# A change to a kernel

A Trainium2 kernel in Tile for eight cores. Each change is traced through the code before it is run; then its result is given, and at the end why.

## The inputs

From the reference program:

~~~python
D_MODEL = 2048
BATCH = 1
SEQ = 256
DEPTH = 2
N_A_LAYERS = DEPTH // 2
N_B_LAYERS = DEPTH - N_A_LAYERS
CONV_WIDTH = 31
CONV_DIM = D_MODEL
HEAD_DIM = 128
N_HEADS = D_MODEL // HEAD_DIM
ATTN_DIM = N_HEADS * HEAD_DIM
DILATED_GROUPS = ((128, 1), (512, 4), (2048, 16))
N_GROUPS = len(DILATED_GROUPS)
BLOCK = 128
N_BUCKETS = 32
MAX_EXACT = N_BUCKETS // 2
MAX_DISTANCE = 2048
EPS = 1e-6
kernel_name = "yoco_conformer_dilated_hybrid"
_drawn_inputs = setup_float32
def setup_float32(seed: int = 0) -> dict:
    key = jax.random.key(0)
    ks = jax.random.split(key, 16)
    f32 = jnp.float32
    D, E = D_MODEL, CONV_DIM
    nrm = lambda k, shape, scale: jax.random.normal(k, shape, f32) * scale
    return {
        "x": nrm(ks[0], (BATCH, SEQ, D), 1.0),
        "a_norm": 1.0 + nrm(ks[1], (N_A_LAYERS, D), 0.02),
        "a_w_in": nrm(ks[2], (N_A_LAYERS, D, 3 * E), D ** -0.5),
        "a_conv_w": nrm(ks[3], (N_A_LAYERS, CONV_WIDTH, E), CONV_WIDTH ** -0.5),
        "a_conv_b": nrm(ks[4], (N_A_LAYERS, E), 0.02),
        "a_ln_g": 1.0 + nrm(ks[5], (N_A_LAYERS, E), 0.02),
        "a_ln_b": nrm(ks[6], (N_A_LAYERS, E), 0.02),
        "a_w_out": nrm(ks[7], (N_A_LAYERS, E, D), E ** -0.5),
        "kv_norm": 1.0 + nrm(ks[8], (D,), 0.02),
        "w_kv": nrm(ks[9], (D, 2 * N_GROUPS * ATTN_DIM), D ** -0.5),
        "b_norm": 1.0 + nrm(ks[10], (N_B_LAYERS, D), 0.02),
        "b_w_in": nrm(ks[11], (N_B_LAYERS, D, (N_GROUPS + 1) * ATTN_DIM), D ** -0.5),
        "b_w_out": nrm(ks[12], (N_B_LAYERS, ATTN_DIM, D), ATTN_DIM ** -0.5),
        "rel_bias": nrm(ks[13], (N_BUCKETS, N_HEADS), 0.2),
        "final_norm": 1.0 + nrm(ks[14], (D,), 0.02),
    }
def setup_float32(seed=0):
    import zlib
    import numpy as np
    out = dict(_drawn_inputs(seed))
    spreads = {}
    factors = {'a_norm': 5.271,
     'a_conv_b': 3.67,
     'a_ln_g': 6.616,
     'a_ln_b': 7.917,
     'kv_norm': 8.0,
     'b_norm': 8.0,
     'rel_bias': 3.376,
     'final_norm': 2.785}
    for name, (base, spread) in spreads.items():
        noise = np.random.default_rng([zlib.crc32(name.encode()), seed]).standard_normal(out[name].shape)
        drawn = base * np.exp(spread * noise) if base else spread * noise
        out[name] = __import__('jax').numpy.asarray(drawn.astype(out[name].dtype))
    for name, factor in factors.items():
        out[name] = (out[name] * factor).astype(out[name].dtype)
    return out
def setup_inputs():
    return {k: jnp.asarray(v).astype(jnp.bfloat16) for k, v in setup_float32(0).items()}
~~~

## The kernel

This version passes the check below. Parts that the changes do not touch are left out, as marked.

~~~python
import math
import ml_dtypes
import numpy as np
from concourse import bass, mybir
BF = mybir.dt.bfloat16
HF = mybir.dt.float16
F32 = mybir.dt.float32
ACT = mybir.ActivationFunctionType
ALU = mybir.AluOpType
AX = mybir.AxisListType
ENG = mybir.EngineType
D = 2048
S = 256
KT = 16
TAPS = 31
PAD = TAPS - 1
EPS = 1e-6
HD = 128
NG = 3
NEG = -1.0e30
GROUP = [list(range(8))]
ALL = ("core_a", "core_b", "hbm")
# ... lines 23 to 30 left out
        "b_norm": (None, ALL),
        "b_w_out": (None, None, ALL),
        "rel_bias": (None, ALL),
        "final_norm": (ALL,),
    }
def _bucket(d):
    if d < 16:
        return d
    v = np.float32(math.log(d / 16.0) / math.log(2048 / 16) * 16)
    return min(16 + int(v), 31)
def _tables():
    onehot = np.zeros((32, 384), np.float32)
    mask = np.zeros((2, NG, 384), np.float32)
    for x in range(384):
        d = 255 - x
        if d >= 0:
            onehot[_bucket(d), x] = 1.0
        for g, (win, dil) in enumerate(((128, 1), (512, 4), (2048, 16))):
            ok = d >= 0 and d % dil == 0 and d // dil <= win // dil
            mask[:, g, x] = 0.0 if ok else NEG
    return onehot, mask
def kernel(tc, ins, outs):
    nc = tc.nc
    onehot_np, mask_np = _tables()
    oh_d = nc.inline_tensor(onehot_np.astype(ml_dtypes.bfloat16), name="t5_onehot")
    mask_d = nc.inline_tensor(mask_np, name="dil_mask")
    jrev_d = nc.inline_tensor(np.ascontiguousarray(np.eye(128, dtype=np.float32)[::-1]).astype(ml_dtypes.bfloat16), name="jrev_c")
    with (
        tc.tile_pool(name="cst", bufs=1) as cst,
        tc.tile_pool(name="wts", bufs=8) as wts,
        tc.tile_pool(name="act", bufs=1) as sb,
        tc.tile_pool(name="tmp", bufs=2) as tmp,
        tc.tile_pool(name="drm", bufs=1, space=bass.MemoryType.DRAM) as drm,
        tc.tile_pool(name="ps", bufs=3, space=bass.MemoryType.PSUM) as ps,
        tc.tile_pool(name="psb", bufs=2, space=bass.MemoryType.PSUM) as psb,
        tc.tile_pool(name="pso", bufs=1, space=bass.MemoryType.PSUM) as pso,
    ):
        st_all = sb.tile([8, 2, 2, 256], BF, name="st_all")
        y_all = sb.tile([128, 2, 8, 2, 128], HF, name="y_all")
        ss_all = sb.tile([8, 2, 2, 128], BF, name="ss_all")
        xk_all = sb.tile([128, 2, 8, 2, 128], HF, name="xk_all")
        xb_all = sb.tile([128, 2, 8, 2, 128], HF, name="xb_all")
        o_all = y_all
        f_all = xk_all[:].rearrange("p h r c f -> p h r (c f)").bitcast(BF)
        fs_all = sb.tile([128, 2, 8, 2], F32, name="fs_all")
        with (
            tc.manual_schedule(engines={ENG.PE, ENG.Activation, ENG.DVE}),
            tc.collective(
                replica_groups=GROUP,
                shared_outs=[st_all[:], y_all[:], ss_all[:], xk_all[:], xb_all[:], fs_all[:]],
                sems=23,
            ) as cc,
        ):
            sems = list(cc.sems)
            def bcast(out_ap, in_ap, pattern):
                sem = sems.pop(0)
                inc = cc.remote_dma_broadcast_einops(out_ap, in_ap, remote_sem=sem, repeat=pattern)
                trig = cc.last_trigger
                cc.wait_inc(sem, inc, acquire=[out_ap])
                return trig
            def after(inst, dep):
                tc.add_manual_dep(
                    inst.ins,
                    dep.ins.name,
                    mybir.DependencyInfo(mybir.DependencyClass.Sync, mybir.DependencyReason.DATA),
                    reason="dma pacing",
                )
            g = nc.gpsimd
            rows = cst.tile([16, 128], BF, name="rows")
            rows_c = cst.tile([64, 128], BF, name="rows_c")
            pid = nc.sync.partition_id()
            x_d = ins["x"].rearrange("o (t p) d -> p (o t) d", p=128)
            xin = [tmp.tile([128, D], BF, tag="xs", bufs=3, name="xin%d" % h) for h in range(2)]
            for lo, hi in ((0, 1024), (1024, 1536), (1536, 2048)):
                nc.scalar.dma_start(out=xin[0][:, lo:hi], in_=x_d[:, 0, lo:hi])
            nc.scalar.preload_act_table_set("natural_log_exp_and_others")
            rows_p = cst.tile([16, 128], BF, name="rows_p")
            nc.vector.memset(rows_p[:], 0.0)
            def wload(name, view, parts=2, dep=None):
                t = wts.tile([128, KT, 256], BF, tag="w", name=name)
                v = view.rearrange("(k p) e -> p k e", p=128)
                n = KT // parts
                for i in range(parts):
                    di = nc.sync.dma_start(out=t[:, i * n:(i + 1) * n, :], in_=v[:, i * n:(i + 1) * n, :])
                    if dep is not None:
                        after(di, dep)
                return t
            def colsl(w, part):
                return w[:, bass.ds(pid * 256 + part * D, 256)]
            class Halves:
                def __init__(self, name, view):
                    self.t = wts.tile([128, KT, 256], BF, tag="w", name=name)
                    self.v = view.rearrange("(k p) e -> p k e", p=128)
                def __getitem__(self, i):
                    return self.t[i]
                def load(self, i, dep=None, parts=2):
                    n = KT // parts
                    di = nc.sync.dma_start(out=self.t[:, i * n:(i + 1) * n, :], in_=self.v[:, i * n:(i + 1) * n, :])
                    if dep is not None:
                        after(di, dep)
            a_w = ins["a_w_in"][0]
            w_b = Halves("w_b", colsl(a_w, 1))
            w_b.load(0, parts=4)
            nc.sync.dma_start(out=rows[0:16, :], in_=ins["a_norm"][0, :].rearrange("(k p) -> k p", p=128))
            nc.scalar.dma_start(out=rows_c[0:62, :], in_=ins["a_conv_w"][0].rearrange("i (c p) -> (i c) p", p=128))
            for i in range(1, 4):
                w_b.load(i, parts=4)
            w_a = wload("w_a", colsl(a_w, 0), 4)
            for i, nm in enumerate(("a_conv_b", "a_ln_g", "a_ln_b", "kv_norm", "b_norm")):
                v = ins[nm][0, :] if nm != "kv_norm" else ins[nm][:]
                nc.sync.dma_start(out=rows_p[2 * i:2 + 2 * i, :], in_=v.rearrange("(k p) -> k p", p=128))
            for q in range(2):
                nc.sync.dma_start(out=xin[1][:, q * 1024:(q + 1) * 1024], in_=x_d[:, 1, q * 1024:(q + 1) * 1024])
            w_z = wload("w_z", colsl(a_w, 2))
            idb = cst.tile([128, 128], BF, name="idb")
            g.memset(idb[:], 1.0)
            g.affine_select(
                out=idb[:], in_=idb[:], compare_op=ALU.is_equal, fill=0.0, base=0, pattern=[[-1, 128]], channel_multiplier=1
            )
            idf = cst.tile([128, 128], F32, name="idf")
            g.tensor_copy(idf[:], idb[:])
            xr = sb.tile([128, 2, 256], BF, name="xr")
            nc.sync.dma_start(out=xr[:], in_=ins["x"][:, :, bass.ds(pid * 256, 256)].rearrange("o (t p) d -> p (o t) d", p=128))
            oh = cst.tile([32, 384], BF, name="oh")
            nc.sync.dma_start(out=oh[:], in_=oh_d[:, :])
            rb = cst.tile([32, 2], BF, name="rb")
            nc.sync.dma_start(out=rb[:], in_=ins["rel_bias"][:, :])
            mk = cst.tile([2 * NG, 384], F32, name="mk")
            nc.sync.dma_start(out=mk[:], in_=mask_d.rearrange("a b f -> (a b) f"))
            gf = cst.tile([128, 256], BF, name="gf")
            nc.sync.dma_start(out=gf[:], in_=ins["final_norm"][:].partition_broadcast(128))
            jrev = cst.tile([128, 128], BF, name="jrev")
            nc.sync.dma_start(out=jrev[:], in_=jrev_d[:, :])
            w_oa = wts.tile([128, KT, 256], BF, tag="w", name="w_oa")
            oa_v = ins["a_w_out"][0].rearrange("(k p) e -> p k e", p=128)
            nc.sync.dma_start(out=w_oa[:, 0:8, :], in_=oa_v[:, 0:8, :])
            w_kv = ins["w_kv"]
            w_v = [Halves("w_v%d" % i, colsl(w_kv, 2 * i + 1)) for i in range(NG)]
            idh = cst.tile([128, 128], HF, name="idh")
            g.tensor_copy(idh[:], idf[:])
            wz_t = cst.tile([128, 512], BF, name="wz_t")
            nc.vector.memset(wz_t[:], 0.0)
            epsb = cst.tile([128, 1], F32, name="epsb")
            nc.vector.memset(epsb[:], EPS)
            mean_c = cst.tile([128, 1], BF, name="mean_c")
            nc.vector.memset(mean_c[:], 1.0 / D)
            mean_h = cst.tile([128, 1], HF, name="mean_h")
            nc.vector.memset(mean_h[:], 1.0 / D)
            ones8 = cst.tile([8, 128], BF, name="ones8")
            nc.vector.memset(ones8[:], 1.0)
            onesb = cst.tile([128, 128], BF, name="onesb")
            nc.vector.memset(onesb[:], 1.0)
            sc_bc = sb.tile([128, 2, 256], F32, name="sc_bc")
            rbA = sb.tile([128, 2, 128], F32, name="rbA")
            sci_tok = sb.tile([128, 2], F32, name="sci_tok")
            pw = pso.tile([128, 512], F32, tag="po", name="pw")
            def warm(n, m):
                for i in range(n):
                    nc.tensor.matmul(pw[:, 0:m], wz_t[:, 0:128], wz_t[:, 0:m], start=True, stop=True)
            warm(8, 512)
            def rstd_from(out, ms, tmp_tile):
                nc.scalar.activation(tmp_tile, ms, ACT.Ln, bias=epsb[:], scale=1.0)
                nc.scalar.activation(out, tmp_tile, ACT.Exp, scale=-0.5)
            def sg1(e, in_, **kw):
                nc.scalar.activation(e, in_, ACT.Exp, scale=-1.0, **kw)
            def sg2(e):
                nc.vector.tensor_scalar(e, e, 1e18, 1.0, ALU.min, ALU.add)
            def sg3(e):
                nc.scalar.activation(e, e, ACT.Ln)
                nc.scalar.activation(e, e, ACT.Exp, scale=-1.0)
            def sigmoid(e, in_):
                sg1(e, in_)
                sg2(e)
                sg3(e)
            prm_a = cst.tile([128, 96], F32, name="prm_a")
            prm = cst.tile([128, 16], F32, name="prm")
            hT = sb.tile([128, 2, KT, 128], HF, tag="hT", name="hT")
            rss = []
            xss = []
            def x_sq(h, ssa, q, on_act, cs=None):
                cs = cs or slice(q * 512, (q + 1) * 512)
                sq = tmp.tile([128, 512], BF, tag="sqj%d" % on_act, name="sq")[:, 0:cs.stop - cs.start]
                if on_act:
                    nc.scalar.activation(sq, xin[h][:, cs], ACT.Square, scale=D ** -0.5, accum_out=ssa[:, q:q + 1])
                else:
                    nc.vector.scalar_tensor_tensor(
                        sq, xin[h][:, cs], 1.0 / D, xin[h][:, cs], ALU.mult, ALU.mult, accum_out=ssa[:, q:q + 1]
                    )
            def x_rs(h, ssa):
                ss = tmp.tile([128, 1], F32, tag="ss", name="ss")
                nc.vector.reduce_sum(ss[:], ssa[:], axis=AX.X)
                rs = tmp.tile([128, 1], F32, tag="rs", name="rs")
                rstd_from(rs[:], ss[:], ss[:])
                rss.append(rs)
                return rs
            def x_diag(rs):
                dd = tmp.tile([128, 2, 128], BF, tag="dd", name="dd")
                nc.vector.tensor_scalar(dd[:, 0, :], idf[:], rs[:], None, ALU.mult)
                nc.vector.scalar_tensor_tensor(dd[:, 1, :], idf[:], rs[:], dd[:, 0, :], ALU.mult, ALU.subtract)
                return dd
            def x_scale(h):
                rs = rss[h]
                sc = tmp.tile([128, 2], F32, tag="sc", name="sc")
                nc.vector.tensor_scalar(sc[:, 0:1], rs[:], 1.0, None, ALU.min)
                nc.vector.reciprocal(sc[:, 1:2], sc[:, 0:1])
                nc.vector.tensor_copy(sci_tok[:, h:h + 1], sc[:, 1:2])
            def x_xs(h, qs, on_act=()):
                xs, rs = xss[h], rss[h]
                for q in qs:
                    cs = slice(q * 512, (q + 1) * 512)
                    if q in on_act:
                        nc.scalar.mul(xs[:, cs], xin[h][:, cs], rs[:])
                    else:
                        nc.vector.tensor_scalar(xs[:, cs], xin[h][:, cs], rs[:], None, ALU.mult)
            def x_tr(h, qs, on_act=(), big=(), late=False):
                for q in qs:
                    if q in big:
                        pt = psb.tile([128, 4, 4, 128], HF, tag="big", name="pt")[:, 0]
                    else:
                        pt = ps.tile([128, 4, 128], HF, tag="pj", name="pt")
# ... lines 251 to 253 left out
                    def ev(q=q, pt=pt):
                        if q in on_act:
                            for j in range(4):
                                k = q * 4 + j
                                nc.scalar.mul(hT[:, h, k, :], pt[:, j, :], prm_a[:, k:k + 1])
                        else:
                            nc.vector.tensor_tensor(
                                hT[:, h, q * 4:q * 4 + 4, :],
                                pt[:, 0:4, :],
                                prm_a[:, q * 4:q * 4 + 4].unsqueeze(2).to_broadcast([128, 4, 128]),
                                ALU.mult,
                            )
# ... lines 266 to 268 left out
            dg = cst.tile([128, 2, TAPS, 128], BF, name="dg")
            pa = ps.tile([128, 512], BF, tag="pj", name="pa")
# ... lines 271 to 273 left out
            ssa0 = tmp.tile([128, 5], F32, tag="ssa0", bufs=1, name="ssa0")
# ... lines 275 to 282 left out
            xss.append(tmp.tile([128, D], HF, tag="xs", bufs=3, name="xs0"))
            x_xs(0, (0, 2, 1, 3), (2,))
            NGT = (TAPS - 1) // 2
            gs = cst.tile([128, NGT, 2], F32, name="gs")
            nc.vector.tensor_tensor(
                gs[:],
                prm_a[:, 36:96].rearrange("p (k f) -> p k f", f=4)[:, :, 0:2],
                prm_a[:, 34:94].rearrange("p (k f) -> p k f", f=4)[:, :, 0:2],
                ALU.add,
            )
            dgs = cst.tile([128, 2, NGT, 128], HF, name="dgs")
            ssa1 = tmp.tile([128, 4], F32, tag="ssa", name="ssa")
            def pool_diag(out, src, n):
                g.affine_select(
                    out=out,
                    in_=src.unsqueeze(2).to_broadcast([128, n, 128]),
                    compare_op=ALU.is_equal,
                    fill=0.0,
                    base=0,
                    pattern=[[0, n], [-1, 128]],
                    channel_multiplier=1,
                )
            def dve_diag(k, n):
                nc.vector.tensor_tensor(
                    dgs[:, 0, k:k + n, :],
                    idb[:].unsqueeze(1).to_broadcast([128, n, 128]),
                    gs[:, k:k + n, 0:1].to_broadcast([128, n, 128]),
                    ALU.mult,
                )
            pool_diag(dg[:, 0], prm_a[:, 32:94:2], TAPS)
            pool_diag(dg[:, 1, 0:16], prm_a[:, 33:65:2], 16)
            pool_diag(dg[:, 1, 16:TAPS], prm_a[:, 65:94:2], 15)
            pool_diag(dgs[:, 1], gs[:, :, 1], NGT)
            def tr0(pool, tag, ks, n, groups):
                pt = pool.tile([128, n, 128], HF, tag=tag, name="pt")
                for j, k in enumerate(ks):
                    nc.tensor.transpose(pt[:, j, :], xss[0][:, k * 128:(k + 1) * 128], idh[:])
                for eng, lo, hi in groups:
                    k = ks[0] + lo
                    if eng == "a":
                        for j in range(lo, hi):
                            nc.scalar.mul(hT[:, 0, ks[j], :], pt[:, j, :], prm_a[:, ks[j]:ks[j] + 1])
                    else:
                        nc.vector.tensor_tensor(
                            hT[:, 0, k:k + hi - lo, :],
                            pt[:, lo:hi, :],
                            prm_a[:, k:k + hi - lo].unsqueeze(2).to_broadcast([128, hi - lo, 128]),
                            ALU.mult,
                        )
# ... lines 332 to 337 left out
            for k in range(3):
                nc.scalar.mul(dgs[:, 0, k, :], idb[:], gs[:, k, 0:1])
            u = sb.tile([128, 2, PAD + S], HF, name="u")
            nc.vector.memset(u[:, :, 0:PAD], 0.0)
            us = sb.tile([128, 2, (PAD + S) // 2], HF, name="us")
            nc.vector.memset(us[:, :, 0:PAD // 2], 0.0)
            dve_diag(3, 4)
            def newA():
                return ps.tile([128, 2, 128], F32, tag="pj", name="pA")
            def projA(p, w, h, ks=range(KT)):
                ks = list(ks)
                for k in ks:
                    for ct in range(2):
                        nc.tensor.matmul(
                            p[:, ct, :],
                            w[:, k, ct * 128:(ct + 1) * 128],
                            hT[:, h, k, :],
                            start=(k == 0 and ct == 0),
                            stop=(k == KT - 1 and ct == 1),
                        )
            def newE():
                return tmp.tile([128, 2, 128], F32, tag="eb", bufs=3, name="e")
            def u_mul(h, p, sg):
                for ct in range(2):
                    nc.vector.tensor_tensor(
                        u[:, ct, PAD + h * 128:PAD + (h + 1) * 128], p[ct][:, ct, :], sg[:, ct, :], ALU.mult
                    )
            c_sb = sb.tile([128, 2, 2, 128], HF, name="c_sb")
            csq = sb.tile([128, 2, 2, 128], BF, name="csq")
# ... lines 367 to 374 left out
            def params():
                pr = ps.tile([128, 512], BF, tag="pj", name="pr")
                nc.tensor.transpose(pr[:, 0:16], rows_p[:], idb[0:16, 0:16])
                nc.vector.tensor_copy(prm[:], pr[:, 0:16])
                nc.vector.tensor_scalar(prm[:, 10:12], prm[:, 4:6], -1.0, None, ALU.mult)
            def us_add(h):
                lo = (PAD + h * 128) // 2
                v = u[:].rearrange("p c (m t) -> p c m t", t=2)
                nc.vector.tensor_tensor(
                    us[:, :, lo:lo + 64], v[:, :, lo:lo + 64, 0], v[:, :, lo:lo + 64, 1], ALU.add
                )
            def conv(h, ct):
                p = ps.tile([128, 512], F32, tag="pj", name="pc")
                for i in range(TAPS):
                    nc.tensor.matmul(
                        p[:, 0:128],
                        dg[:, ct, i, :],
                        u[:, ct, h * 128 + i:h * 128 + i + 128],
                        start=(i == 0),
                        stop=(i == TAPS - 1),
                    )
                nc.vector.tensor_scalar(c_sb[:, h, ct, :], p[:, 0:128], cb(ct), None, ALU.add)
                nc.scalar.activation(csq[:, h, ct, :], p[:, 0:128], ACT.Square, bias=cb(ct))
            def conv2(h, ct, pool=ps, tag="pj"):
                p = ps.tile([128, 512], F32, tag="pj", name="pc")
                pC = pool.tile([128, 512], F32, tag=tag, name="pcs")
# ... lines 401 to 418 left out
                for k in range(NGT + 1):
                    nc.tensor.matmul(
                        pC[:, 0:64],
                        dg[:, ct, 0, :] if k == 0 else dgs[:, ct, k - 1, :],
                        us[:, ct, b + k:b + k + 64],
                        start=(k == 0),
# ... lines 425 to 427 left out
                t = tmp.tile([128, 2, 65], F32, tag="ctmp", name="ctmp")
                nc.vector.tensor_copy(t[:, 1, :], p[:, 64:129])
                nc.vector.tensor_tensor(t[:, 0, 0:64], p[:, 0:64], t[:, 1, 1:65], ALU.add)
                nc.vector.scalar_tensor_tensor(c2[:, :, 0], p[:, 0:64], cb(ct), t[:, 1, 0:64], ALU.add, ALU.add)
                nc.vector.scalar_tensor_tensor(c2[:, :, 1], pC[:, 0:64], cb(ct), t[:, 0, 0:64], ALU.add, ALU.subtract)
                nc.scalar.activation(csq[:, h, ct, :], c_sb[:, h, ct, :], ACT.Square)
            def stats(h, mid=None):
                p = psb.tile([128, 1024], F32, tag="big", name="pst")
                for ct in range(2):
                    nc.tensor.matmul(p[0:1, 0:128], mean_h[:], c_sb[:, h, ct, :], start=(ct == 0), stop=(ct == 1))
                if mid is not None:
                    mid()
                for ct in range(2):
                    nc.tensor.matmul(p[0:1, 128:256], mean_c[:], csq[:, h, ct, :], start=(ct == 0), stop=(ct == 1))
                return p
            def hl(p, n, mark):
                st = tmp.tile([1, 2, n], BF, tag="st%d" % n, name="st")
                marks[mark] = nc.scalar.copy(st[:, 0, :], p[0:1, 0:n])
                nc.vector.tensor_tensor(st[:, 1, :], p[0:1, 0:n], st[:, 0, :], ALU.subtract)
                return st
            def stats_send(h, p):
                st = hl(p, 256, "e1%d" % h)
                trig["e1%d" % h] = bcast(
                    st_all[:, h].rearrange("p a f -> p (a f)"), st[:].rearrange("p a f -> p (a f)"), "R p f -> S (R p) f"
                )
            def ln_mm(h):
                p = pso.tile([128, 2, 128], F32, tag="po", name="pl")
                for i in range(2):
                    nc.tensor.matmul(
                        p[:].rearrange("p a b -> p (a b)"), ones8[:], st_all[:, h, i, :], start=(i == 0), stop=(i == 1)
                    )
                return p
            def ln_rs(h, p, mid=None):
                d = tmp.tile([128, 2, 128], F32, tag="d", name="d")
                va = tmp.tile([128, 128], F32, tag="va", name="va")
# ... lines 463 to 472 left out
            def ln_x(h, d, va, e, mid=None):
                for ct in range(2):
                    nc.vector.scalar_tensor_tensor(d[:, ct, :], d[:, ct, :], lg(ct), va[:], ALU.mult, ALU.mult)
                    sg1(e[:, ct, :], d[:, ct, :], bias=nlb(ct))
                    if ct == 0 and mid is not None:
                        mid()
            def ez_den(e):
                nc.vector.tensor_scalar(e, e, 4.0e9, 1.0, ALU.min, ALU.add)
            def ln_y(h, d, e, ez, pz, mid=None, eb=None):
                q = tmp.tile([128, 2, 128], F32, tag="q", name="q")
                y = tmp.tile([128, 2, 128], HF, tag="y", name="y")
# ... lines 484 to 488 left out
                if eb is None:
                    for ct in range(2):
                        sg3(e[:, ct, :])
                else:
                    for v in (e[:, 0, :], eb[:]):
                        nc.scalar.activation(v, v, ACT.Ln)
                    for v in (e[:, 0, :], eb[:]):
                        nc.scalar.activation(v, v, ACT.Exp, scale=-1.0)
                    sg3(e[:, 1, :])
                for ct in range(2):
                    nc.vector.scalar_tensor_tensor(q[:, ct, :], d[:, ct, :], lb(ct), pz[:, ct, :], ALU.add, ALU.mult)
                if mid is not None:
                    mid()
# ... lines 502 to 505 left out
            x1T = sb.tile([128, 2, S], F32, name="x1T")
            xres = sb.tile([128, 2, S], F32, name="xres")
            bsrc = sb.tile([128, 2, 2, 128], HF, name="bsrc")
            def prep_s(h, dd):
                p = psb.tile([128, 1024], F32, tag="big", name="psc")
                for i in range(2):
                    nc.tensor.matmul(p[:, 0:128], onesb[:], dd[:, i, :], start=(i == 0), stop=(i == 1))
                nc.scalar.copy(rbA[:, h, :], p[:, 0:128])
            def prep_c(h):
                x_scale(h)
                nc.vector.tensor_scalar(sc_bc[:, h, 0:128], rbA[:, h, :], 1.0, None, ALU.min)
                nc.scalar.activation(sc_bc[:, h, 128:256], sc_bc[:, h, 0:128], ACT.Ln)
                nc.scalar.activation(sc_bc[:, h, 128:256], sc_bc[:, h, 128:256], ACT.Exp, scale=-1.0)
            def prep_x():
                pt = psb.tile([128, 2, 2, 128], BF, tag="big", name="px")
                for h in range(2):
                    for ct in range(2):
                        nc.tensor.transpose(pt[:, ct, h, :], xr[:, h, ct * 128:(ct + 1) * 128], idb[:])
                nc.vector.tensor_copy(xres[:].rearrange("p c (h f) -> p c h f", h=2), pt[:])
            KORD = list(range(0, KT, 2)) + list(range(1, KT, 2))
            def outA(h, ct):
                p = ps.tile([128, 512], F32, tag="pj", name="pO")
                for k in KORD:
                    nc.tensor.matmul(
                        p[:, 0:128],
                        w_oa[:, k, ct * 128:(ct + 1) * 128],
                        y_all[:, h, k // 2, k % 2, :],
                        start=(k == KORD[0]),
                        stop=(k == KORD[-1]),
                    )
                return p
            def outA_ev(h, ct, p, sq):
                hs = slice(h * 128, (h + 1) * 128)
                ksrc = tmp.tile([128, 128], HF, tag="ksrc", name="ksrc")
                nc.vector.tensor_tensor(x1T[:, ct, hs], p[:, 0:128], xres[:, ct, hs], ALU.add)
                nc.vector.scalar_tensor_tensor(
                    ksrc[:], x1T[:, ct, hs], gk(ct), sc_bc[:, h, 0:128], ALU.mult, ALU.mult
                )
                trig["e3%d" % h] = bcast(xk_all[:, h, :, ct, :], ksrc[:], "R p f -> S p R f")
                nc.scalar.activation(sq[:, ct, :], x1T[:, ct, hs], ACT.Square)
                nc.vector.scalar_tensor_tensor(
                    bsrc[:, h, ct, :], x1T[:, ct, hs], gb(ct), sc_bc[:, h, 0:128], ALU.mult, ALU.mult
                )
            def e3b(h):
                trig["e3b%d" % h] = bcast(xb_all[:, h], bsrc[:, h], "R p c f -> S p R c f")
            def ssx(h, sq):
                p = psb.tile([128, 1024], F32, tag="big", name="pss")
                for ct in range(2):
                    nc.tensor.matmul(p[0:1, 0:128], mean_c[:], sq[:, ct, :], start=(ct == 0), stop=(ct == 1))
                st = hl(p, 128, "e3s%d" % h)
                trig["e3s%d" % h] = bcast(
                    ss_all[:, h].rearrange("p a f -> p (a f)"), st[:].rearrange("p a f -> p (a f)"), "R p f -> S (R p) f"
                )
            rbc = sb.tile([128, S], F32, name="rbc")
            rtok = sb.tile([128, 2], F32, name="rtok")
            def rstdB(h):
                p = pso.tile([128, 512], F32, tag="po", name="pr")
                for i in range(2):
                    nc.tensor.matmul(p[:, 0:128], ones8[:], ss_all[:, h, i, :], start=(i == 0), stop=False)
                for i in range(2):
                    nc.tensor.matmul(p[:, 128:129], ss_all[:, h, i, :], ones8[:, 0:1], start=False, stop=(i == 1))
                l1 = tmp.tile([128, 129], F32, tag="l1", name="l1")
                rstd_from(l1[:], p[:, 0:129], l1[:])
                nc.vector.tensor_tensor(rtok[:, h:h + 1], l1[:, 128:129], sci_tok[:, h:h + 1], ALU.mult)
                nc.vector.tensor_tensor(rbc[:, h * 128:(h + 1) * 128], l1[:, 0:128], sc_bc[:, h, 128:256], ALU.mult)
            v_sb = sb.tile([128, 2, NG, 256], BF, name="v_sb")
            def mmV(gi, h):
                p = ps.tile([128, 512], F32, tag="pj", name="pV")
                for k in KORD:
                    nc.tensor.matmul(
                        p[:, 0:256], xk_all[:, h, k // 2, k % 2, :], w_v[gi][:, k, :], start=(k == KORD[0]), stop=(k == KORD[-1])
                    )
                return p
            def evV(gi, h, p):
                nc.scalar.mul(v_sb[:, h, gi, :], p[:, 0:256], rtok[:, h:h + 1])
            def projT(w, src, hd):
                p = ps.tile([128, 512], F32, tag="pj", name="pT")
                for k in KORD:
                    nc.tensor.matmul(
                        p[:, 0:256],
                        w[:, k, hd * 128:(hd + 1) * 128],
                        src[:, :, k // 2, k % 2, :],
                        start=(k == KORD[0]),
                        stop=(k == KORD[-1]),
                    )
                return p
            brev = []
            def bias_rb():
                rb3 = cst.tile([32, 2, NG], BF, name="rb3")
                nc.vector.tensor_copy(rb3[:], rb[:].unsqueeze(2).to_broadcast([32, 2, NG]))
                return rb3
            def bias_mm(rb3):
                pb = psb.tile([128, 1024], F32, tag="big", name="pb")
                nc.tensor.matmul(pb[0:2 * NG, 0:384], rb3[:].rearrange("p a b -> p (a b)"), oh[:], start=True, stop=True)
                return pb
            def bias_row(pb):
                brow = cst.tile([2 * NG, 384], BF, name="brow")
                nc.vector.tensor_tensor(brow[:], mk[:], pb[0:2 * NG, 0:384], ALU.add)
                bd = drm.tile([2 * NG, 384], BF, name="bd")
                nc.sync.dma_start(out=bd[:], in_=brow[:])
                return bd
            def bias_load(bd, dep):
                bt = cst.tile([128, 2, NG, 256], BF, name="brev")
                src = bass.AP(bd[:].tensor, bd[:].offset, [[1, 128], [384, 6], [1, 256]])
                after(g.dma_start(out=bt[:].rearrange("p a b f -> p (a b) f"), in_=src), dep)
                brev.append(bt)
            def mmK(hd, h, p=None, ks=None):
                p = p or ps.tile([128, 512], F32, tag="pj", name="pK")
                for k in ks or KORD:
                    nc.tensor.matmul(
                        p[:, 0:128],
                        w_k[0][:, k, hd * 128:(hd + 1) * 128],
                        xk_all[:, h, k // 2, k % 2, :],
                        start=(k == KORD[0]),
                        stop=(k == KORD[-1]),
                    )
                return p
            def evK(hd, h, p):
                hs = slice(h * 128, (h + 1) * 128)
                nc.vector.tensor_tensor(kT[:, hd, 0, hs], p[:, 0:128], rbc[:, hs], ALU.mult)
            b_w = ins["b_w_in"][0]
            w_k = [None] * NG
            p_b0 = newA()
            projA(p_b0, w_b, 0, (0, 1, 2, 3, 4, 5, 6, 7, 12, 13, 14, 8, 9, 10, 11, 15))
            e_b0 = newE()
            sigmoid(e_b0[:], p_b0[:])
            dve_diag(7, 8)
            p_a0 = [newA() for ct in range(2)]
            for ks, cts in ((range(0, 12), None), (range(12, KT), (0,)), (range(12, KT), (1,))):
                for k in ks:
                    for ct in cts or (0, 1):
                        nc.tensor.matmul(
# ... lines 638 to 651 left out
            xss.append(tmp.tile([128, D], HF, tag="xs", bufs=3, name="xs1"))
# ... lines 653 to 656 left out
            x_tr(1, (0,))
            ev1 = x_tr(1, (1,), (), (1,), late=True)
            p_z = newA()
            stats_send(0, stats(0, lambda: projA(p_z, w_z, 0, range(0, 2))))
            ev1()
            x_tr(1, (2,))
            w_v[0].load(0, marks["e10"])
            after(nc.sync.dma_start(out=w_oa[:, 8:16, :], in_=oa_v[:, 8:16, :]), marks["e10"])
            w_v[0].load(1, marks["e10"])
            w_v[1].load(0, marks["e10"])
# ... lines 667 to 688 left out
            prep_x()
            bd = bias_row(pb)
            conv2(1, 0)
            conv2(1, 1, pso, "po")
            dd1 = x_diag(rs1)
            sq0 = tmp.tile([128, 2, 128], BF, tag="sqx", name="sqx")
# ... lines 695 to 720 left out
            kqT = sb.tile([128, 2, 2, NG, S], HF, tag="hT", name="kqT")
            kT = kqT[:, 0]
            qT = kqT[:, 1]
            pv0 = mmV(0, 0)
            rstdB(0)
# ... lines 726 to 731 left out
            sq1 = tmp.tile([128, 2, 128], BF, tag="sqx", name="sqx")
# ... lines 733 to 739 left out
            evK(1, 0, p1)
            dep = trig["e31"]
            w_k[2] = wload("w_k2", colsl(w_kv, 4), dep=dep)
            w_q = [wload("w_q%d" % gi, colsl(b_w, gi), dep=dep) for gi in range(NG)]
            w_zb = wload("w_zb", colsl(b_w, NG), dep=dep)
            w_ob = wload("w_ob", ins["b_w_out"][0], dep=dep)
            bias_load(bd, dep)
            szB = sb.tile([128, 2, S], F32, name="szB")
            y2 = sb.tile([128, 2, 2, 128], HF, name="y2")
            def projK(gi, hd):
                p = projT(w_k[gi], xk_all, hd)
                nc.vector.tensor_tensor(kT[:, hd, gi, :], p[:, 0:256], rbc[:], ALU.mult)
            def proj_half(w, hd, t):
                p = ps.tile([128, 512], F32, tag="pj", name="pH")
                for k in KORD:
                    nc.tensor.matmul(
                        p[:, 0:128],
                        w[:, k, hd * 128:(hd + 1) * 128],
                        xb_all[:, t, k // 2, k % 2, :],
                        start=(k == KORD[0]),
                        stop=(k == KORD[-1]),
                    )
                return p
            def projQ(gi, hd, t):
                ts = slice(t * 128, (t + 1) * 128)
                p = proj_half(w_q[gi], hd, t)
                nc.vector.scalar_tensor_tensor(qT[:, hd, gi, ts], p[:, 0:128], HD ** -0.5, rbc[:, ts], ALU.mult, ALU.mult)
            def projZ(hd, t):
                return proj_half(w_zb, hd, t)
            def z1(t, p):
                zz = tmp.tile([128, 128], F32, tag="zz", name="zz")
                nc.vector.tensor_tensor(zz[:], p[:, 0:128], rbc[:, t * 128:(t + 1) * 128], ALU.mult)
                e = tmp.tile([128, 128], F32, tag="ez", name="ez")
                sg1(e[:], zz[:])
                return zz, e
            def z2(hd, t, zz, e):
                nc.vector.tensor_tensor(szB[:, hd, t * 128:(t + 1) * 128], zz[:], e[:], ALU.mult)
            def att_s(hd, t):
                n = 128 * (t + 1)
                s = psb.tile([128, 1024], F32, tag="big", name="s")
                ts = slice(t * 128, (t + 1) * 128)
                banks = [[0, 1], [2]] if t == 1 else [[0, 1, 2]]
                for gs in banks:
                    lo, hi = gs[0], gs[-1] + 1
                    nc.tensor.matmul(s[:, lo * n:hi * n], jrev[:], brev[0][:, hd, lo:hi, 256 - n:256], start=True, stop=False)
                    for gi in gs:
                        nc.tensor.matmul(
                            s[:, gi * n:(gi + 1) * n], qT[:, hd, gi, ts], kT[:, hd, gi, 0:n], start=False, stop=(gi == gs[-1])
                        )
                nm = tmp.tile([128, 1], F32, tag="nm", name="nm")
                nc.vector.reduce_max(nm[:], s[:, 0:NG * n], axis=AX.X, negate=True)
                return t, s, nm
            def att_e(t, s, nm):
                n = 128 * (t + 1) * NG
                pe = tmp.tile([128, 768], BF, tag="pe", name="pe")
                den = tmp.tile([128, 1], F32, tag="den", name="den")
                nc.scalar.activation(pe[:, 0:n], s[:, 0:n], ACT.Exp, bias=nm[:], accum_out=den[:])
                return pe, den
            def att_d(pe, den):
                rd = tmp.tile([128, 1], F32, tag="rd", name="rd")
                nc.vector.reciprocal(rd[:], den[:])
                dr = tmp.tile([128, 128], BF, tag="dr", name="dr")
                nc.vector.tensor_scalar(dr[:], idb[:], rd[:], None, ALU.mult)
                return pe, dr
            def att_tb(pe, dr, blocks, dst):
                for i, b in enumerate(blocks):
                    nc.tensor.matmul(
                        dst[:, i * 128:(i + 1) * 128], pe[:, b * 128:(b + 1) * 128], dr[:], start=True, stop=True
                    )
            def pts_tile(i):
                return tmp.tile([128, 384], BF, tag="pts%d" % i, name="pts")
            def att_o(hd, t, pts, po):
                nb = t + 1
                for b in range(NG * nb):
                    gi, kb = b // nb, b % nb
                    nc.tensor.matmul(
                        po[:, hd * 128:(hd + 1) * 128],
                        v_sb[:, kb, gi, hd * 128:(hd + 1) * 128],
                        pts[b // 3][:, (b % 3) * 128:(b % 3 + 1) * 128],
                        start=(b == 0),
                        stop=(b == NG * nb - 1),
                    )
            def att_y(hd, t, po):
                ts = slice(t * 128, (t + 1) * 128)
                nc.vector.tensor_tensor(y2[:, t, hd, :], po[:, hd * 128:(hd + 1) * 128], szB[:, hd, ts], ALU.mult)
            def send_y(hd, t):
                bcast(o_all[:, t, :, hd, :], y2[:, t, hd, :], "R p f -> S p R f")
            xhl = sb.tile([128, 2, 2, S], BF, name="xhl")
            g.tensor_copy(xhl[:, 0], x1T[:])
            g.tensor_tensor(xhl[:, 1], x1T[:], xhl[:, 0], ALU.subtract)
            def x1tok(h):
                for j, parts in enumerate((((0, 0, 128, 0), (1, 0, 32, 128)), ((1, 32, 128, 0),))):
                    for n, (ct, lo, hi, o) in enumerate(parts):
                        for i in range(2):
                            nc.tensor.matmul(
                                pf[h][j][:, o:o + hi - lo],
                                xhl[:, i, ct, h * 128:(h + 1) * 128],
                                idb[:, lo:hi],
                                start=(n == 0 and i == 0),
                                stop=False,
                            )
            p = mmV(0, 1)
            rstdB(1)
            evV(0, 1, p)
            for gi in (1, 2):
                evV(gi, 1, mmV(gi, 1))
            for hd in range(2):
                evK(hd, 1, mmK(hd, 1))
            for gi in (1, 2):
                projK(gi, 0)
            def outB(h, hd):
                for ct, (lo, hi) in enumerate(CB):
                    for r in range(8):
                        nc.tensor.matmul(
                            pf[h][ct][:, 0:hi - lo],
                            o_all[:, h, r, hd, :],
                            w_ob[:, 2 * r + hd, lo:hi],
                            start=False,
                            stop=(hd == 1 and r == 7),
                        )
            CB = [(0, 160), (160, 256)]
            x2g = [[sb.tile([128, hi - lo], BF, name="x2g%d%d" % (h, lo)) for lo, hi in CB] for h in range(2)]
            fs = [sb.tile([128, 2], F32, name="fs%d" % h) for h in range(2)]
            def big():
                return psb.tile([128, 2, 512], F32, tag="big", name="ptp")
            for gi in (1, 2):
                projK(gi, 1)
            for hd in range(2):
                for gi in range(NG):
                    projQ(gi, hd, 0)
            a00 = att_s(0, 0)
            a10 = att_s(1, 0)
            a00 = att_e(*a00)
            a10 = att_e(*a10)
            a00 = att_d(*a00)
            z00 = z1(0, projZ(0, 0))
# ... lines 876 to 893 left out
            po = pso.tile([128, 512], F32, tag="po", name="po0")
# ... lines 895 to 898 left out
            bcast(o_all[:, 0], y2[:, 0], "R p h f -> S p R h f")
            a01 = att_e(*att_s(0, 1))
            projQ(0, 1, 1)
            projQ(1, 1, 1)
# ... lines 903 to 910 left out
            a11 = att_s(1, 1)
            a11 = att_e(*a11)
            z01 = z1(1, projZ(0, 1))
            po = pso.tile([128, 512], F32, tag="po", name="po1")
# ... lines 915 to 919 left out
            pf = [[ps.tile([128, 512], F32, tag="pj", name="pF%d" % i) for i in range(2)]]
            pf.append([ps.tile([128, 512], F32, tag="pj", name="pF2")])
# ... lines 922 to 936 left out
            po1 = psb.tile([128, 1024], F32, tag="big", name="po1b")
# ... lines 938 to 941 left out
            pf[1].append(pso.tile([128, 512], F32, tag="po", name="pF3"))
# ... lines 943 to 945 left out
            jk = tmp.tile([128, 256], BF, tag="jk", name="jk")
            def fin_x(h, ct):
                lo, hi = CB[ct]
                nc.vector.tensor_tensor(x2g[h][ct][:], pf[h][ct][:, 0:hi - lo], gf[:, lo:hi], ALU.mult)
                bcast(f_all[:, h, :, lo:hi], x2g[h][ct][:], "R p f -> S p R f")
            def fin_sq(h, ct):
                lo, hi = CB[ct]
                nc.scalar.activation(
                    jk[:, lo:hi], pf[h][ct][:, 0:hi - lo], ACT.Square, scale=D ** -0.5, accum_out=fs[h][:, ct:ct + 1]
                )
            def fin_fs(h):
                bcast(fs_all[:, h], fs[h][:], "R p f -> S p R f")
            def fin_sum(h):
                sf = tmp.tile([128, 1], F32, tag="sf", name="sf")
                nc.vector.reduce_sum(sf[:], fs_all[:, h].rearrange("p r c -> p (r c)"), axis=AX.X)
                return sf
            def fin_rs(sf):
                rstd_from(sf[:], sf[:], sf[:])
            def fin_out(h, ot, sf, lo, hi):
                nc.vector.tensor_scalar(ot[:, lo:hi], f_all[:, h, lo:hi], sf[:], None, ALU.mult)
                nc.sync.dma_start(
                    out=o_d[:, h, lo * 256:hi * 256], in_=ot[:, lo:hi].rearrange("p r f -> p (r f)")
                )
            o_d = outs[0].rearrange("o (t p) d -> p (o t) d", p=128)
            ots = [tmp.tile([128, 8, 256], BF, tag="xs", bufs=3, name="ot") for h in range(2)]
# ... lines 971 to 985 left out
            fin_rs(sf1)
            for lo, hi in ((0, 2), (2, 4), (4, 8)):
                fin_out(1, ots[1], sf1, lo, hi)
~~~

## The check

Each version is built for the chip and then run in the instruction-level simulator with its race detector on. The run must end, and the outputs must be finite and agree with the reference within bounds. A version can fail by a data race, a semaphore race, a deadlock, NaN or inf, wrong values, a read of memory that it has not written, or a refusal by the build. The simulator fills memory that was never written with NaN and refuses most reads of bytes that still belong to an earlier tile. Tile gives a tile its slot at its first write; tiles of one tag take their slots in the order in which the code first writes them, while other ready work may be reordered; a deadlock over slots is found when the kernel is built. The race detector takes semaphore waits and drains, with what follows from them, as order. Queue order serves between TensorE's matmuls and transposes, except in the row-tile case below; on another engine it does not order a compute instruction's write after an earlier compute instruction's read, whatever the distance. It also counts as data races, when nothing orders them, two engines on one PSUM bank and 32-partition quadrant, reads included; two matmuls from different row tiles of one tiling mode into one bank and quadrant; and two Pool instructions in which different Q7 cores both read or both write the same 16 partitions, the cores being counted from each operand's start partition. A wait on an engine's compute instruction covers its earlier compute instructions. Most reads of SBUF or PSUM bytes last written under another tensor's name are refused, padding included.

## Change 1, to the kernel above

~~~diff
--- before.py
+++ after.py
@@ -54,7 +54,6 @@
     onehot_np, mask_np = _tables()
     oh_d = nc.inline_tensor(onehot_np.astype(ml_dtypes.bfloat16), name="t5_onehot")
     mask_d = nc.inline_tensor(mask_np, name="dil_mask")
-    jrev_d = nc.inline_tensor(np.ascontiguousarray(np.eye(128, dtype=np.float32)[::-1]).astype(ml_dtypes.bfloat16), name="jrev_c")
     with (
         tc.tile_pool(name="cst", bufs=1) as cst,
         tc.tile_pool(name="wts", bufs=8) as wts,
@@ -159,8 +158,6 @@
             nc.sync.dma_start(out=mk[:], in_=mask_d.rearrange("a b f -> (a b) f"))
             gf = cst.tile([128, 256], BF, name="gf")
             nc.sync.dma_start(out=gf[:], in_=ins["final_norm"][:].partition_broadcast(128))
-            jrev = cst.tile([128, 128], BF, name="jrev")
-            nc.sync.dma_start(out=jrev[:], in_=jrev_d[:, :])
             w_oa = wts.tile([128, KT, 256], BF, tag="w", name="w_oa")
             oa_v = ins["a_w_out"][0].rearrange("(k p) e -> p k e", p=128)
             nc.sync.dma_start(out=w_oa[:, 0:8, :], in_=oa_v[:, 0:8, :])
@@ -589,7 +586,7 @@
                         stop=(k == KORD[-1]),
                     )
                 return p
-            brev = []
+            bias_q = []
             def bias_rb():
                 rb3 = cst.tile([32, 2, NG], BF, name="rb3")
                 nc.vector.tensor_copy(rb3[:], rb[:].unsqueeze(2).to_broadcast([32, 2, NG]))
@@ -605,10 +602,10 @@
                 nc.sync.dma_start(out=bd[:], in_=brow[:])
                 return bd
             def bias_load(bd, dep):
-                bt = cst.tile([128, 2, NG, 256], BF, name="brev")
-                src = bass.AP(bd[:].tensor, bd[:].offset, [[1, 128], [384, 6], [1, 256]])
+                bt = cst.tile([128, 2, NG, 256], BF, name="bias_t")
+                src = bass.AP(bd[:].tensor, bd[:].offset + 127, [[-1, 128], [384, 6], [1, 256]])
                 after(g.dma_start(out=bt[:].rearrange("p a b f -> p (a b) f"), in_=src), dep)
-                brev.append(bt)
+                bias_q.append(bt)
             def mmK(hd, h, p=None, ks=None):
                 p = p or ps.tile([128, 512], F32, tag="pj", name="pK")
                 for k in ks or KORD:
@@ -778,22 +775,28 @@
                 n = 128 * (t + 1)
                 s = psb.tile([128, 1024], F32, tag="big", name="s")
                 ts = slice(t * 128, (t + 1) * 128)
-                banks = [[0, 1], [2]] if t == 1 else [[0, 1, 2]]
-                for gs in banks:
-                    lo, hi = gs[0], gs[-1] + 1
-                    nc.tensor.matmul(s[:, lo * n:hi * n], jrev[:], brev[0][:, hd, lo:hi, 256 - n:256], start=True, stop=False)
-                    for gi in gs:
-                        nc.tensor.matmul(
-                            s[:, gi * n:(gi + 1) * n], qT[:, hd, gi, ts], kT[:, hd, gi, 0:n], start=False, stop=(gi == gs[-1])
-                        )
+                for gi in range(NG):
+                    nc.tensor.matmul(
+                        s[:, gi * n:(gi + 1) * n], qT[:, hd, gi, ts], kT[:, hd, gi, 0:n], start=True, stop=True
+                    )
                 nm = tmp.tile([128, 1], F32, tag="nm", name="nm")
-                nc.vector.reduce_max(nm[:], s[:, 0:NG * n], axis=AX.X, negate=True)
-                return t, s, nm
-            def att_e(t, s, nm):
+                sn = tmp.tile([128, 768], F32, tag="sn", name="sn")
+                nc.vector.tensor_tensor_reduce(
+                    sn[:, 0:NG * n].rearrange("p (g k) -> p g k", g=NG),
+                    s[:, 0:NG * n].rearrange("p (g k) -> p g k", g=NG),
+                    bias_q[0][:, hd, :, 256 - n:256],
+                    -1.0,
+                    3.0e38,
+                    ALU.add,
+                    ALU.min,
+                    nm[:],
+                )
+                return t, sn, nm
+            def att_e(t, sn, nm):
                 n = 128 * (t + 1) * NG
                 pe = tmp.tile([128, 768], BF, tag="pe", name="pe")
                 den = tmp.tile([128, 1], F32, tag="den", name="den")
-                nc.scalar.activation(pe[:, 0:n], s[:, 0:n], ACT.Exp, bias=nm[:], accum_out=den[:])
+                nc.scalar.activation(pe[:, 0:n], sn[:, 0:n], ACT.Exp, bias=nm[:], scale=-1.0, accum_out=den[:])
                 return pe, den
             def att_d(pe, den):
                 rd = tmp.tile([128, 1], F32, tag="rd", name="rd")
~~~

### Trace

1. Hunks in order:
- The constants `jrev_d` and SBUF `jrev` [128,128] with its sync DMA go (256 bytes per partition).
- `brev` becomes `bias_q`. The tile becomes `bias_t`, same shape and pool, and its DRAM source goes from offset 0, step 1 to offset +127, step -1.
- `att_s` loses the `jrev` matmul. Each q·k matmul becomes its own group with `start=True, stop=True`. A new tmp tile `sn` [128,768] F32, tag "sn", is filled by `tensor_tensor_reduce`, which also fills `nm`. `reduce_max` goes.
- `att_e` reads `sn` with `scale=-1.0` instead of PSUM `s`.

2. Does any printed use of the removed names remain? `jrev` was read only in the matmul of `att_s`, and `brev[0]` only there. That line is replaced. `bias_load(bd, dep)` appends to `bias_q` before the first `att_s(0, 0)`. The left-out stretches cannot be checked for these names.

3. Does the reversed source give the same bias? Old: partition p of `brev` held bd[p + 384r + f]. `jrev` is an eye with its rows reversed, so jrev.T @ brev gives row i = brev[127-i], which is bd[127 - i + 384r + f]. New: partition i reads bd[127 - i + 384r + f] directly.
- i=0, f=0: 127. i=64: 63. i=127: 0.
- Meaning: x = 127 - i + f, so d = 255 - x = 128 + i - f. For t=0, f starts at 128, so key j = f-128 gives d = i - j. For t=1, f starts at 0, so d = (128+i) - j. Both are right.

4. Does the source stay inside `bd`? The lowest index is 0 (i=127, r=0, f=0). The highest is 127 + 5·384 + 255 = 2302, against 2304 elements. Row r ends at most at 382 within its 384, so no row spills over.

5. Is a step of -1 on dim 0 allowed in a DMA source? The rule that dim 0 must step exactly one row concerns compute operands in SBUF and PSUM. This source is DRAM. The destination `bt` keeps 128 partitions with positive steps, and each run of 256 elements is contiguous, so the shape is 128 × 6 runs. The Trainium skill does not say whether a negative DRAM step is accepted, so no refusal follows from a known rule. Some risk remains.

6. Is the load ordered after the write of `bd`? `nc.sync.dma_start(out=bd[:], in_=brow[:])` writes the tile, and the hand-built AP still names `bd[:].tensor`, so the tracked read-after-write remains. `after(..., dep)` is unchanged. The reader moves from PE to DVE and still reads through the tile `bias_q[0]`, so a semaphore wait is generated for it.

7. PSUM groups at t=0: n=128, outputs 0:128, 128:256, 256:384 in F32, all in the first bank of `s` (512 columns). The second `start=True` clears the bank's written bits and leaves the data. The first group is already complete with its one matmul, so nothing accumulates later onto cleared bits. At t=1: n=256, outputs 0:256 and 256:512 in bank 0, 512:768 in bank 1. No output crosses a bank. The Trainium skill's page "PSUM — Partial Sum Buffer" states that only bits are cleared and old bytes stay readable, so the three blocks survive.

8. Are the three matmuls different row tiles? Each contracts over 128 partitions into 128 partitions, so all take the full array. TensorE queue order is enough for them.

9. Is the new vector instruction legal? Its inputs are `s` (PSUM) and `bias_q[0][:, hd, :, 256 - n:256]` (SBUF bf16), so only one tensor comes from PSUM. Shapes: [128,3,n] for in0, in1 and out. The output is F32 in SBUF. There are not two SBUF inputs, so the quadrant hang condition does not apply. The min reduce into F32 `nm` is not a low-precision sum.

10. Arithmetic, taking the operands as scale -1.0 and start value 3.0e38: sn = -(s+b), nm = min(3.0e38, min sn) = -max(s+b). The largest masked entry of `sn` is about 1e30, below 3.0e38. `att_e` computes exp(-1·sn + nm) = exp(s + b - max), exactly the old argument. A masked entry becomes exp(-1e30) = 0. d=0 is open in every group, so the maximum is finite and `den` is at least 1. The Trainium skill does not give this instruction's argument order. The printed values fit one consistent reading.

11. Waits removed with the ACT read of `s`: slot release of tag "big" now follows the DVE read. PE's next writer of the slot waits for that DVE read through the tile's release. ACT no longer touches the bank, so one possible conflict pair disappears.

12. Can tag "sn", bufs=2, deadlock? Order: att_s(0,0), att_s(1,0), att_e, att_e, then `a01 = att_e(*att_s(0, 1))`, then `a11 = att_s(1, 1)`, `a11 = att_e(*a11)`. The third `sn` needs the first `att_e`, which is earlier on the ACT queue. The fourth needs the second, also earlier. At most two are live. `nm` has the same pattern. No cycle.

13. Does `sn` hold unwritten bytes where read? DVE writes 0:NG·n and ACT reads 0:n' with n' = 128(t+1)·3: 384 or 768, equal in both. The tile's own name covers them.

14. Space: `sn` adds 2·3072 = 6144 bytes and `jrev` gives back 256, net +5888. The printed tiles, padded to 32 bytes:
- wts: 65536.
- act: about 59328 (with `kqT` sharing the "hT" slot).
- cst without `jrev`: about 34272, with dg 15872 and dgs 7680 the largest.
- tmp: xs 12288, sqj 4096, eb 3072, pe 3072, pts 3072, and the rest, about 43680, plus sn 6144 = 49824.
- Sum: 208960 bytes, against about 208 KiB. About 4032 bytes remain.

15. Is 4032 enough for tiles in left-out lines? `ln_rs` and `ln_y` are partly left out and may hold small tags. One more double-buffered [128,128] F32 tag costs 1024 and would fit; four or more would not. The total cannot be formed exactly, and nothing printed crosses the limit. This remains a real risk of a refusal.

16. Weighing: the value mapping, bounds, PSUM bits, ordering and slots all close. The riskiest new access is the DMA with `[[-1, 128], [384, 6], [1, 256]]` from offset 127, closed for bounds by indices 0 to 2302 but not by any rule on the sign. Second is the space left for `sn`. Should either fail, the build would refuse the kernel. The printed lines show no fault, so a pass is expected.

Verdict before the run: it passes the check (chance of passing: 73 in 100).

### Result

The version was refused by the build.

~~~text
ValueError: I-1148: neuron-cc cannot compile the DMA traced at kernel.py:708. Its source access pattern on bd_698 is [[-1, 128], [384, 6], [1, 256]] ([step, count] in elements, after Bass reshaped it to match the other side), starting at element 127. Dim 0 has a step of -1, and only a later dim may step backwards through DRAM. Issue one DMA for each step of dim 0, or copy in forward order and reorder afterwards (a matmul with a flipped identity reverses the partitions of finite values).
~~~

## Trying a fix

The build refuses the source of `bias_load`: on `bd` its pattern is [[-1, 128], [384, 6], [1, 256]], starting at element 127, and dim 0 may not step backwards through DRAM. The change turned [1, 128] into [-1, 128] and added the offset 127, so that partition i reads 127 - i + 384r + f without `jrev`. Step 5 raised the sign but closed it as a risk only. The repair must give the same values with a forward dim 0. If `bd` holds 128 copies of each row of 384, partition i can read copy i: 384i + 127 - i + f = 127 + 383i + f, with rows 128·384 = 49152 apart. Reversing the rows instead would make the last dim step backwards, one element per descriptor; a flipped matmul needs SBUF that is short. No other printed DMA steps backwards.

~~~diff
--- before.py
+++ after.py
@@ -599,10 +599,10 @@
                 brow = cst.tile([2 * NG, 384], BF, name="brow")
                 nc.vector.tensor_tensor(brow[:], mk[:], pb[0:2 * NG, 0:384], ALU.add)
-                bd = drm.tile([2 * NG, 384], BF, name="bd")
-                nc.sync.dma_start(out=bd[:], in_=brow[:])
+                bd = drm.tile([2 * NG, 128, 384], BF, name="bd")
+                nc.sync.dma_start(out=bd[:], in_=brow[:].unsqueeze(1).to_broadcast([2 * NG, 128, 384]))
                 return bd
             def bias_load(bd, dep):
                 bt = cst.tile([128, 2, NG, 256], BF, name="bias_t")
-                src = bass.AP(bd[:].tensor, bd[:].offset + 127, [[-1, 128], [384, 6], [1, 256]])
+                src = bass.AP(bd[:].tensor, bd[:].offset + 127, [[383, 128], [128 * 384, 6], [1, 256]])
                 after(g.dma_start(out=bt[:].rearrange("p a b f -> p (a b) f"), in_=src), dep)
                 bias_q.append(bt)
~~~

All source steps are now positive. The last element read is 127 + 383·127 + 5·49152 + 255 = 294783, below 294912, and each run stays inside one written copy. `bd` grows in DRAM only, so SBUF is as before. New risk: the write repeats an SBUF source with step 0. The first message may also hide a refusal of `tensor_tensor_reduce` or of the space for `sn`, which stays the larger doubt. Chance of passing: 66 in 100.

The patched version passed the check.

The run confirms that the source with forward steps builds and that the values agree; the patched version was not run on a chip. The patch cures the fault for the check and adds no order. It gives up DRAM: `bd` holds 294912 elements instead of 2304. "a flipped matmul needs SBUF that is short" is unproven: `jrev` and another `bias_t` take 3328 bytes, under the trace's 4032.

## Why change 1 failed

The rule comes from the build: in a DMA source in DRAM, dim 0 may not step backwards, even when every address lies inside the tensor. Before the change the reversal of the partitions was done in the matmul with `jrev`, so the load could read `bd` in forward order.

On a chip. The build refuses this version, so no program exists and nothing reaches a chip.

The trace in hindsight. Step 5 reached the exact place and asked the right question. It set aside the rule for compute operands and went on because no known rule spoke against the pattern. That left the question open, and step 16 still turned it into an expected pass. The printed code did carry a hint: the old kernel spent a constant, a load and a matmul per bank on a flip that one sign in the access pattern would seem to give for nothing, although that matmul also put the bias into PSUM.

Step 4's bounds and step 3's mapping hold, and the patched version relies on the mapping. Step 14's total counts only the printed tiles, so the bytes it leaves are an upper bound; the patched version keeps `sn` as it is and fits. Steps 9 and 10, on `tensor_tensor_reduce` and its sign, also concern lines that the patched version keeps unchanged.

To carry over. When a change puts a negative step into a DMA source in DRAM, check which dim carries the step: the build refuses it on dim 0 and, by its message, lets only a later dim step backwards.
